# A change to a kernel

A Trainium2 kernel in raw Bass. Each change is traced through the code before it is run; then its result is given, and at the end why.

## The inputs

From the reference program:

~~~python
D_MODEL = 1024
BATCH = 1
SEQ = 256
DEPTH = 2
DEC_BATCH = 8
DEC_SEQ = 4
PAST_LEN = 256
PAGE_SIZE = 128
SSD_EXPAND = 2
D_INNER = SSD_EXPAND * D_MODEL
SSD_HEAD_DIM = 64
SSD_HEADS = D_INNER // SSD_HEAD_DIM
SSD_GROUPS = 8
SSD_HPG = SSD_HEADS // SSD_GROUPS
D_STATE = 128
CONV_WIDTH = 4
CONV_DIM = D_INNER + 2 * SSD_GROUPS * D_STATE
SSD_CHUNK = 128
ATTN_HEAD_DIM = 64
HEADS_PER_GROUP = 4
WINDOWS = (128, 512, 2048)
DILATIONS = (1, 4, 16)
N_DIL_GROUPS = 3
ATTN_HEADS = N_DIL_GROUPS * HEADS_PER_GROUP
ATTN_WIDTH = ATTN_HEADS * ATTN_HEAD_DIM
ATTN_OUT_WIDTH = HEADS_PER_GROUP * ATTN_HEAD_DIM
ATTN_BLOCK = 128
ATTN_SCALE = ATTN_HEAD_DIM ** -0.5
REL_BUCKETS = 32
REL_MAX_DIST = 2048
D_FF = 2816
FFN_RES = 0.5
NORM_EPS = 1e-6
IN_SIZES = (D_INNER, CONV_DIM, SSD_HEADS, ATTN_WIDTH, ATTN_WIDTH, ATTN_WIDTH, D_MODEL, D_MODEL)
IN_WIDTH = D_INNER + CONV_DIM + SSD_HEADS + 3 * ATTN_WIDTH + 2 * D_MODEL
kernel_name = 'hybrid_ssd_dilated_attn_decoder'
~~~

The reference program's inputs, by name, type and shape:

~~~text
x_prompt: float32 [1, 256, 1024]
x_sample: float32 [8, 4, 1024]
cache_kv_w128: float32 [2, 8, 128, 2, 4, 64]
cache_kv_w512: float32 [2, 8, 256, 2, 4, 64]
cache_kv_w2048: float32 [2, 8, 256, 2, 4, 64]
state_conv: float32 [2, 8, 3, 4096]
state_ssm: float32 [2, 8, 32, 64, 128]
rel_bias: float32 [32, 12]
ffn1_norm: float32 [2, 1024]
ffn1_w13: float32 [2, 1024, 5632]
ffn1_w2: float32 [2, 2816, 1024]
mix_norm: float32 [2, 1024]
w_in: float32 [2, 1024, 10528]
conv_w: float32 [2, 4, 4096]
conv_b: float32 [2, 4096]
dt_bias: float32 [2, 32]
a_log: float32 [2, 32]
d_skip: float32 [2, 32]
ssd_norm: float32 [2, 2048]
w_ssd_out: float32 [2, 2048, 1024]
w_attn_out: float32 [2, 256, 1024]
w_o: float32 [2, 1024, 1024]
ffn2_norm: float32 [2, 1024]
ffn2_w13: float32 [2, 1024, 5632]
ffn2_w2: float32 [2, 2816, 1024]
final_norm: float32 [1024]
~~~

## The kernel

This version passes the check below. Parts that the changes do not touch are left out, as marked.

~~~python
from contextlib import ExitStack
import numpy as np
import concourse.bass as bass
from concourse import mybir
F32 = mybir.dt.float32
F32R = mybir.dt.float32r
ALU = mybir.AluOpType
ACT = mybir.ActivationFunctionType
AX = mybir.AxisListType
P = 128
D = 1024
KD = D // P
TP = 256
NB, NT = 8, 4
TS = NB * NT
T = TP + TS
# ... lines 17 to 19 left out
KI = DI // P
CONV = 4096
KC = CONV // P
CW = 4
HEADS = 32
HD = 64
NS = 128
G = 8
HPG = 4
# ... lines 29 to 32 left out
SCALE = HD ** -0.5
# ... lines 34 to 37 left out
C_DT = C_XBC + CONV
C_Q = C_DT + HEADS
C_G = C_Q + 3 * AW
PADDED = CW - 1 + TP + NB * (CW - 1 + NT)
SEQ0 = CW - 1 + TP
RUN = CW - 1 + NT
CONVED = PADDED - (CW - 1)
PITCH = 320
KEYS = (128, 256, 64)
OLD = sum(KEYS)
# ... lines 48 to 53 stand in the diff
OFF_W = RUN * NT
M_W13A = 0
M_W2A = M_W13A + PAIRS_W13
M_QKV = M_W2A + PAIRS_W2
M_XBC = M_QKV + PAIRS_QKV
M_SIDE = M_XBC + PAIRS_XBC
M_G = M_SIDE + PAIRS_SIDE
M_AO = M_G + PAIRS_G
M_SO = M_AO + PAIRS_AO
M_WO = M_SO + PAIRS_SO
# ... lines 64 to 79 left out
assert XBC_START + sum(XBC_KEYS + XBC_SOFTMAX + XBC_VALUES + XBC_PROMPT) == KC
SIDE_TILES = 3 * G
# ... lines 82 to 136 left out
    def __init__(self, sem, per, credit=0):
        self.sem, self.per, self.credit = sem, per, credit
    def at(self, layer, n):
        return layer * self.per + (n + self.credit)
def trunk(nc, x_prompt, x_sample, cache_kv_w128, cache_kv_w512, cache_kv_w2048, state_conv, state_ssm,
          rel_bias, ffn1_norm, ffn1_w13, ffn1_w2, mix_norm, w_in, conv_w, conv_b, dt_bias, a_log,
          d_skip, ssd_norm, w_ssd_out, w_attn_out, w_o, ffn2_norm, ffn2_w13, ffn2_w2, final_norm,
          c_square, c_small, c_pick, c_line, c_line_mask, c_hot, c_mask, c_delta,
          y_prompt, y_sample, kv0_prompt, kv1_prompt, kv2_prompt, conv_prompt, ssm_prompt,
          kv0_sample, kv1_sample, kv2_sample, conv_sample, ssm_sample):
    DEPTH = w_in.shape[0]
# ... lines 148 to 153 stand in the diff
    def place(name, shape, dt=F32, at=None):
        size = 4 * int(np.prod(shape[1:]))
        size += -size % 32
        if at is None:
            at = cursor[0]
            cursor[0] += size
        assert at + size <= 229344, (name, at + size)
        return nc.alloc_sbuf_tensor_at(name, shape, dt, offset=at)
    raw = [place(f"w_raw{s}", [P, UNIT]) for s in range(2)]
    w_hi = [place(f"w_hi{s}", [P, UNIT], F32R) for s in range(2)]
# ... lines 164 to 173 left out
    attn_at = cursor[0]
    attn = place("attn", [P, 2, T])
    silu_z = place("silu_z", [P, 2, T], at=attn_at)
# ... lines 177 to 181 left out
    ident, ones, tri, sgt = (square[:, n, :] for n in range(4))
    tri_sel_s, sel_s, tri_s, sgt_s = (small[:, 0:TS + NB], small[:, TS:TS + NB], small[:, 0:TS],
                                      small[:, TS + NB:2 * TS + NB])
    sgt_4 = small[:, 2 * TS + NB:]
    vec_a = place("vec_a", [P, P])
    vec_b = place("vec_b", [80, P])
    conv_wt = place("conv_wt", [P, CW * KC])
    vecs = place("vecs", [P, 80])
    V_CONVB, V_F1, V_MIX, V_F2, V_SSD, V_FIN = 0, 32, 40, 48, 56, 72
    rows3 = place("rows3", [P, 3, HEADS])
    a_head = place("a_head", [P, HEADS])
    skip = place("skip", [P, KI])
    eps = place("eps", [P, 1])
# ... lines 195 to 200 stand in the diff
    dt_w = [place(f"dt_w{n}", [P, 3, HEADS]) for n in range(3)]
    to_end = place("to_end", [P, 4, HEADS])
    F_AT = cursor[0]
    flat = place("flat", [P, KC, PITCH])
    h_hi = place("h_hi", [P, KF, T], F32R, at=F_AT)
    gates = flat[:, KI:2 * KI, 0:T]
    R1 = cursor[0]
    cursor[0] += 39168
    h_lo = place("h_lo", [P, KF, T], F32R, at=R1)
    qkv = place("qkv", [P, 18, T], at=R1)
    conv_in = place("conv_in", [NB * (CW - 1), CONV], at=R1 + 20736)
    kv_p = place("kv_p", [P, 2, NG, 2, 256], at=R1 + 20736)
    kv_s = place("kv_s", [TS, NG, 2, 256], at=R1 + 20736 + 12288)
    conv_out = place("conv_out", [27, CONV], at=R1)
    y_hi = place("y_hi", [P, KI, T], F32R, at=R1)
    y_lo = place("y_lo", [P, KI, T], F32R, at=R1 + 4 * KI * T)
    R2 = cursor[0]
    class Plan:
        def __init__(self, at):
            self.now = at
        def __call__(self, name, shape, dt=F32):
            size = 4 * int(np.prod(shape[1:]))
            size += -size % 32
            at, self.now = self.now, self.now + size
            return place(name, shape, dt, at=at)
    r = Plan(R2)
    x_in = r("x_in", [P, 2, D])
    xs_in = r("xs_in", [TS, D])
    rf = Plan(R1 + 4 * KF * T)
    lines = rf("lines", [HPG, NG, W_LINE])
    line_mask = rf("line_mask", [HPG, NG, W_LINE])
    rf = Plan(F_AT + 4 * KF * T)
# ... lines 233 to 238 left out
    r = Plan(R2)
# ... lines 240 to 246 left out
    r = Plan(R2)
    kv_in = [r(f"kv_in{n}", [P, 4, 256]) for n in range(KV_BUFS)]
    sc_s = place("sc_s", [P, OLD + NEW], at=r.now)
    k_t = [r(f"k_t{n}", [P, 2, OLD]) for n in range(2)]
    st = place("st", [P, 4, P], at=ao_at)
    st_new = place("st_new", [TS, NG, P], at=ao_at + 4 * 4 * P)
    stat_s = [r(f"stat_s{n}", [P, 1]) for n in range(3)]
    r = Plan(R2)
    sc_p = [r(f"sc_p{n}", [P, NG, 2 * P]) for n in range(2)]
    pt_p = [r(f"pt_p{n}", [P, NG, 2, P]) for n in range(2)]
    stat_p = [[r(f"stat_p{n}_{m}", [P, 1]) for m in range(3)] for n in range(2)]
    acc = place("acc", [P, 2, PADDED], at=R1 + 4 * 12 * T)
    tails = place("tails", [P, KC, 9, CW - 1], at=R1 + 16384)
    assert 4 * KC * 27 + 16384 <= 4 * 18 * T
# ... lines 261 to 289 stand in the diff
    print_free = 229344 - cursor[0]
    assert print_free > 24000
    ps = nc.alloc_psum_tensor("ps", [P, 8, 512], F32)
    with ExitStack() as ctx:
        def sem(name, per, credit=0):
            return Signal(ctx.enter_context(nc.semaphore(name)), per, credit)
        settled = sem("settled", 0)
        const_in = sem("const_in", 0)
        x_in_ready = sem("x_in_ready", 0)
        start_in = sem("start_in", 0)
# ... lines 300 to 322 left out
        u_hi_ready = sem("u_hi_ready", 3 * 4)
        u_ready = sem("u_ready", 3 * 4)
        silu_ready = sem("silu_ready", 2 * PAIRS_W13)
        h_ready = sem("h_ready", 2 * PAIRS_W13)
        conv_state_in = sem("conv_state_in", 16)
        conv_state_turned = sem("conv_state_turned", 1)
        conv_state_ready = sem("conv_state_ready", 1)
        dt_turned = sem("dt_turned", 1)
        dt_exp_asked = sem("dt_exp_asked", 1)
        dt_exp_ready = sem("dt_exp_ready", 1)
# ... lines 333 to 338 stand in the diff
        q_diag_ready = sem("q_diag_ready", 1)
        cache_in = [sem(f"cache_in{n}", 16 * 3 * 2 * NB // KV_BUFS) for n in range(KV_BUFS)]
        k_turned = sem("k_turned", NB)
        k_t_ready = sem("k_t_ready", NB)
        v_used = sem("v_used", NB)
        scores_t_ready = sem("scores_t_ready", 1)
        st_ready = sem("st_ready", 1)
        sc_s_product = sem("sc_s_product", 1)
        max_s_ready = sem("max_s_ready", 1)
        exp_s_ready = sem("exp_s_ready", 1)
# ... lines 349 to 352 left out
        o_s_copied = sem("o_s_copied", 1)
# ... lines 354 to 359 left out
        pt_p_ready = sem("pt_p_ready", 8)
        o_p_ready = sem("o_p_ready", 8)
        attn_ready = sem("attn_ready", 1)
        xbc_first = sem("xbc_first", XBC_UNITS)
        xbc_taken = sem("xbc_taken", KC)
        conv_ready = sem("conv_ready", XBC_UNITS)
        xbc_ready = sem("xbc_ready", XBC_UNITS)
        tails_ready = sem("tails_ready", XBC_UNITS)
        tails_turned = sem("tails_turned", 8)
        tails_copied = sem("tails_copied", 8)
# ... lines 370 to 380 stand in the diff
        h_mid_product = sem("h_mid_product", G)
        h_mid_ready = sem("h_mid_ready", G)
        y_product = sem("y_product", G)
        y_read = sem("y_read", G)
        h_end_ready = sem("h_end_ready", G)
        h_end_out = sem("h_end_out", 16 * G)
        h0_in = [sem(f"h0_in{n}", 16 * len(range(n, KI, 3))) for n in range(3)]
        h0_turned = sem("h0_turned", KI)
        h0_t_ready = sem("h0_t_ready", KI)
        h0_product = sem("h0_product", KI)
        state_product = sem("state_product", G)
        state_read = sem("state_read", 4 * G)
        h_new_ready = sem("h_new_ready", G)
# ... lines 394 to 396 left out
        silu_z_ready = sem("silu_z_ready", G)
        z_used = sem("z_used", G)
# ... lines 399 to 412 left out
        TILE_B, TILE_C = KI, KI + G
# ... lines 414 to 416 left out
        def wait(eng, signal, layer, n):
            eng.wait_ge(signal.sem, signal.at(layer, n))
        def settle(eng):
            eng.sem_inc(settled.sem, 1)
        @block.sync
        def _(sp):
            def unit(s, m, dst, src):
                sp.wait_ge(lo_ready[s].sem, m + 1)
                settle(sp)
# ... lines 426 to 441 left out
            with sp.Fori(0, DEPTH) as l:
                sp.wait_ge(vec_turned.sem, l + 1)
                settle(sp)
# ... lines 445 to 454 left out
                settle(sp)
                for n, v in enumerate((dt_bias, a_log, d_skip)):
                    sp.dma_start(rows3[:, n, :], v[bass.ds(l, 1)].broadcast_to((P, HEADS)))\
# ... lines 458 to 469 left out
                settle(sp)
# ... lines 471 to 473 left out
                def cache(n):
# ... lines 475 to 481 left out
                    settle(sp)
# ... lines 483 to 507 left out
                        xbc(n)
                        n += 1
                tiles += sum(XBC_SOFTMAX)
                for count in XBC_VALUES:
                    while n < min(tiles // 2 + 4, XBC_UNITS):
                        xbc(n)
                        n += 1
                    if b < 2 * NB:
                        cache(b)
                        b += 1
                    tiles += count
# ... lines 519 to 524 stand in the diff
                         columns(w_in, l, (C_G if gate else C_Z) + 256 * j))
                def states(t):
                    if t >= 3:
                        wait(sp, h_new_out[t % 3], l, 16 * (t // 3))
# ... lines 529 to 541 stand in the diff
                        if n < 2 * PAIRS_SIDE:
                            side(n)
                        else:
                            j = n - 2 * PAIRS_SIDE + G // 2
                            unit(n % 2, m + (M_SIDE + n // 2), raw[n % 2][:].rearrange("p (k n) -> p k n", k=KD),
                                 columns(w_in, l, C_G + 256 * j))
                rows(m + M_AO, w_attn_out, l, 0, 1)
                with sp.Fori(0, PAIRS_SO) as i:
                    rows(m + (M_SO + i), w_ssd_out, l, i * 512)
                with sp.Fori(0, PAIRS_WO) as i:
# ... lines 552 to 565 left out
        def _(act):
# ... lines 567 to 569 left out
            def high_unit(s, m):
                act.wait_ge(raw_in[s].sem, m * 16 + 16)
                act.wait_ge(unit_done[s].sem, m + 1)
                act.activation(w_hi[s][:], raw[s][:], ACT.Copy).then_inc(hi_ready[s].sem, 1)
            def norm(l, n, ready, m):
# ... lines 575 to 583 left out
                for part in range(4):
                    tiles = slice(2 * part, 2 * part + 2)
                    wait(act, normed_part, l, 4 * n - 3 + part)
                    act.activation(u_hi[:, tiles], full[:, tiles], ACT.Copy).then_inc(u_hi_ready.sem, 1)
# ... lines 588 to 607 left out
            with act.Fori(0, DEPTH) as l:
# ... lines 609 to 615 left out
                act.activation(dt_fm[:, 0:TP], ps[0:HEADS, 0, 0:TP], ACT.Copy)
                act.activation(dt_fm[:, TP:].rearrange("p (j c) -> p j c", j=4),
                               ps[0:HEADS, 0, TP:T].unsqueeze(1).broadcast_to((HEADS, 4, TS)), ACT.Copy)\
# ... lines 619 to 621 left out
                act.activation(qkv[:, 0:2, :], ps[:, 2:4, 0:T], ACT.Copy).then_inc(evac[1].sem, 1)
                with act.Fori(1, PAIRS_QKV) as i:
                    for s in range(2):
                        high_unit(s, m + (M_QKV + 1 + i))
                        act.wait_ge(unit_done[s].sem, m + (M_QKV + 2 + i))
                        act.activation(qkv[:, bass.ds(i * 4 + (2 * s - 2), 2), :], ps[:, 2 * s:2 * s + 2, 0:T],
                                       ACT.Copy).then_inc(evac[s].sem, 1)
                def xbc_silu(n):
                    wait(act, conv_ready, l, n + 1)
                    tiles = slice(2 * n, 2 * n + 2)
                    act.activation(flat[:, tiles, 0:TP], acc[:, :, 0:TP], ACT.Silu)
                    act.activation(flat[:, tiles, TP:T].rearrange("p t (b c) -> p t b c", c=NT),
                                   acc[:, :, SEQ0:PADDED].rearrange("p t (b c) -> p t b c", c=RUN)
                                   [:, :, :, 0:NT], ACT.Silu).then_inc(xbc_ready.sem, 1)
                def xbc(q):
# ... lines 637 to 641 left out
                    act.activation(flat[:, q, SEQ0:PADDED].rearrange("p (b c) -> p b c", c=RUN)[:, :, CW - 1:],
                                   ps[:, bank, TP:T].rearrange("p (b c) -> p b c", c=NT), ACT.Copy)
                    act.activation(flat[:, q, CW - 1:SEQ0], ps[:, bank, 0:TP], ACT.Copy).then_inc(xbc_taken.sem, 1)
                    if q % 2:
                        high_unit(n % 2, m + (M_XBC + n // 2 + 1))
                        if n:
                            xbc_silu(n - 1)
                    return q + 1
                wait(act, dt_exp_asked, l, 1)
                act.activation(dt_w[0][:], dt_w[1][:], ACT.Exp)
                act.activation(a_head[:], rows3[:, 1, :], ACT.Exp).then_inc(dt_exp_ready.sem, 1)
                q = 0
# ... lines 654 to 661 stand in the diff
                    act.activation(k_t[b % 2][:, 1, :], ps[:, 5 + 2 * (b % 2), 0:OLD], ACT.Copy)\
                        .then_inc(k_t_ready.sem, 1)
                key_tiles(0)
                for b in range(NB):
                    if b + 1 < NB:
                        key_tiles(b + 1)
                    for _ in range(XBC_KEYS[b]):
                        q = xbc(q)
                wait(act, scores_t_ready, l, 1)
                act.activation(st[:, 0:3, :], ps[:, 0, 0:3 * P].rearrange("p (k c) -> p k c", k=3), ACT.Copy)
                act.activation(st[0:64, 3, :], ps[0:64, 0, 3 * P:4 * P], ACT.Copy)
                act.activation(st_new[:], ps[0:TS, 1, 0:3 * P].rearrange("p (k c) -> p k c", k=3), ACT.Copy)\
# ... lines 674 to 677 left out
                act.activation(sc_s[:], sc_s[:], ACT.Exp, bias=stat_s[0][:], accum_out=stat_s[1][:])\
# ... lines 679 to 682 left out
                act.activation(st[:, 0:3, :], ps[:, 4, 0:3 * P].rearrange("p (k c) -> p k c", k=3), ACT.Copy)
                act.activation(st[0:64, 3, :], ps[0:64, 4, 3 * P:4 * P], ACT.Copy)
                act.activation(st_new[:], ps[0:TS, 5, 0:3 * P].rearrange("p (k c) -> p k c", k=3), ACT.Copy)\
# ... lines 686 to 688 left out
                def exponentials(n):
                    k = n % 2 + 1
                    wait(act, max_p_ready, l, n + 1)
                    act.activation(sc_p[n % 2][:, :, 0:k * P], sc_p[n % 2][:, :, 0:k * P], ACT.Exp,
# ... lines 693 to 695 left out
                for n in range(2 * HPG):
# ... lines 697 to 699 left out
                    act.activation(pt_p[n % 2][:, :, 0:k, :].rearrange("p g k c -> p k g c"), src[:, 0:k],
                                   ACT.Copy).then_inc(pt_p_ready.sem, 1)
# ... lines 702 to 707 left out
                for n in range(8):
                    wait(act, tails_turned, l, n + 1)
                    act.activation(conv_out[:, n * 512:(n + 1) * 512], ps[0:27, n, :], ACT.Copy)\
                        .then_inc(tails_copied.sem, 1)
                def side(q):
# ... lines 713 to 716 left out
                    else:
                        wait(act, side_first, l, n + 1)
                    if not gate and not half and j:
                        wait(act, z_used, l, j)
                    dst = gates[:, 2 * j + half, :] if gate else silu_z[:, half, :]
                    act.activation(dst, ps[:, SIDE_BANK, 0:T], ACT.Copy).then_inc(side_taken.sem, 1)
                    if half and not gate:
                        act.drain()
                        act.activation(silu_z[:], silu_z[:], ACT.Silu).then_inc(silu_z_ready.sem, 1)
                def side_high(q):
# ... lines 727 to 743 stand in the diff
                    for n in range(2):
                        last = act.activation(b_diag[:, n, :], ps[:, 7, 256:384], ACT.Copy, scale=pick[:, n:n + 1])
                    last.then_inc(b_ready.sem, 1)
                    if g and g % 2 == 0:
                        side_high(3 * g - 1)
                    side(3 * g)
                    wait(act, h_mid_product, l, g + 1)
                    act.activation(h_mid[:], ps[:, 7, 0:256], ACT.Copy).then_inc(h_mid_ready.sem, 1)
                    if g % 2:
                        side_high(3 * g)
# ... lines 754 to 756 left out
                    act.activation(h_end[:], ps[:, 7, 256:512].rearrange("p (t n) -> p t n", t=2), ACT.Copy)\
                        .then_inc(h_end_ready.sem, 1)
                    for t in range(2):
                        wait(act, h0_turned, l, 2 * g + t + 1)
                        act.activation(h0_t[:], ps[:, 4:6, :].rearrange("p k (b c) -> p (k b) c", c=P), ACT.Copy)\
# ... lines 762 to 765 left out
                side_high(3 * G - 1)
                wait(act, z_used, l, G)
                for n in (3, 2, 1, 0):
# ... lines 769 to 771 left out
                    act.activation(y_sq[:, 4 * n:4 * n + 4, :], flat[:, 4 * n:4 * n + 4, 0:T], ACT.Square)\
# ... lines 773 to 796 left out
            for c in range(2):
                last = act.activation(y_out[:, c, :].rearrange("p (k c) -> p k c", k=2),
                                      ps[:, 2 * c:2 * c + 2, :], ACT.Copy)
            last.then_inc(end_copied.sem, 1)
        @block.vector
        def _(dve):
            def low_unit(s, m):
                dve.wait_ge(hi_ready[s].sem, m + 1)
                dve.tensor_tensor(w_lo[s][:], raw[s][:], w_hi[s][:].bitcast(F32), ALU.subtract)\
# ... lines 806 to 809 left out
            def split(hi, lo, src):
# ... lines 811 to 813 left out
                return dve.tensor_tensor(lo, src, hi.bitcast(F32), ALU.subtract)
# ... lines 815 to 820 left out
            def norm(l, n, gain):
                def low_part(part):
                    tiles = slice(2 * part, 2 * part + 2)
                    wait(dve, u_hi_ready, l, 4 * n - 3 + part)
                    dve.tensor_tensor(u_lo[:, tiles], full[:, tiles], u_hi[:, tiles].bitcast(F32), ALU.subtract)\
# ... lines 826 to 869 left out
            with dve.Fori(0, DEPTH) as l:
# ... lines 871 to 884 left out
                bias3 = rows3[:, 0, :].unsqueeze(1).broadcast_to((P, 3, HEADS))
                dve.tensor_copy(dt_raw[:], ps[:, 4, 0:3 * HEADS].rearrange("p (c h) -> p c h", c=3))
                for half in range(2):
                    h = slice(64 * half, 64 * half + 64)
# ... lines 889 to 915 left out
                dve.scalar_tensor_tensor(out=da[:], in0=dt[:], scalar=-1.0,
                                         in1=a_head[:].unsqueeze(1).broadcast_to((P, 3, HEADS)),
                                         op0=ALU.mult, op1=ALU.mult).then_inc(da_ready.sem, 1)
                for half in range(2):
                    h = slice(64 * half, 64 * half + 64)
                    last = dve.tensor_copy(q_diag[h, :, :, NT * half:NT * half + NT],
                                           qkv[h, 0:6, TP:T].rearrange("p t (b q) -> p t b q", q=NT))
                last.then_inc(q_diag_ready.sem, 1)
                wait(dve, conv_state_turned, l, 1)
                dve.memset(flat[:, :, 0:CW - 1], 0.0)
                for t in range(0, KC, 16):
                    last = dve.tensor_copy(flat[:, t:t + 16, SEQ0:PADDED].rearrange("p t (b c) -> p t b c", c=RUN)
# ... lines 928 to 938 left out
                def xbc(n):
# ... lines 940 to 942 left out
                    dve.tensor_copy(tails[:, 2 * n:2 * n + 2], flat[:, 2 * n:2 * n + 2, TP:TP + 9 * RUN]
# ... lines 944 to 947 left out
                    for w in range(CW):
                        for t in range(2):
                            tile = 2 * n + t
                            src, dst = flat[:, tile, w:w + CONVED], acc[:, t, 0:CONVED]
# ... lines 952 to 968 left out
                dve.drain()
                dve.tensor_reduce(stat_s[2][:], sc_s[:], AX.X, ALU.max)
                dve.drain()
                dve.tensor_scalar(stat_s[0][:], stat_s[2][:], -1.0, None, ALU.mult).then_inc(max_s_ready.sem, 1)
                wait(dve, exp_s_ready, l, 1)
                dve.reciprocal(stat_s[2][:], stat_s[1][:])
                dve.drain()
                dve.tensor_scalar(sc_s[:], sc_s[:], stat_s[2][:], None, ALU.mult).then_inc(p_s_ready.sem, 1)
                done = (XBC_START + sum(XBC_KEYS)) // 2
                left = sum(XBC_PROMPT) // 2 + 1
# ... lines 979 to 984 stand in the diff
                        src = ps[h, 6 + pair, 0:64].rearrange("p (b c) -> p b c", b=NB)
                        last = dve.tensor_copy(attn[h, pair, TP:T].rearrange("p (b q) -> p b q", q=NT),
                                               src[:, :, NT * half:NT * half + NT])
                last.then_inc(o_s_copied.sem, 1)
                wait(dve, bias_in, 0, 16 * 12)
                def scores(n):
                    i, c, k = n // 2, n % 2, n % 2 + 1
                    bias = bias_p[:].rearrange("p (g i) c -> p g i c", g=NG)[:, :, i, (1 - c) * P:]
                    wait(dve, sc_p_product, l, n + 1)
                    dve.scalar_tensor_tensor(out=sc_p[n % 2][:, 0:2, 0:k * P],
# ... lines 995 to 1011 left out
                def outputs(n):
                    i, c = n // 2, n % 2
                    h = slice(64 * (i % 2), 64 * (i % 2) + 64)
# ... lines 1015 to 1023 left out
                    if n >= 1:
                        outputs(n - 1)
                    if n % 2 and n < 2 * HPG - 1:
                        xbc(XBC_UNITS - left + n // 2)
                outputs(2 * HPG - 1)
                split(ao_hi[:], ao_lo[:], attn[:]).then_inc(attn_ready.sem, 1)
                xbc(XBC_UNITS - 1)
                wait(dve, to_end_ready, l, 1)
                wait(dve, kv_out, l, 16 * 6)
                def times_z(g):
                    wait(dve, silu_z_ready, l, g + 1)
# ... lines 1035 to 1059 stand in the diff
                for g in range(G):
                    heads = slice(HPG * g, HPG * g + HPG)
                    wait(dve, ssd_turned, l, g + 1)
                    if g:
                        wait(dve, state_product, l, g)
                    for c in range(2):
                        dve.tensor_tensor(xdt[:, c, :].rearrange("p (h e) -> p h e", h=HPG),
                                          ps[:, c, 0:256].rearrange("p (h e) -> p h e", h=HPG),
                                          dt[:, c, heads].unsqueeze(2).broadcast_to((P, HPG, HD)), ALU.mult)
                        dve.tensor_tensor(cbm[:, c, :], ps[:, 3, c * P:(c + 1) * P], tri, ALU.mult)
                    dve.tensor_tensor(xdt_s[:].rearrange("p (h e) -> p h e", h=HPG),
                                      ps[:, 1, 256:512].rearrange("p (h e) -> p h e", h=HPG),
                                      dt[:, 2, heads].unsqueeze(2).broadcast_to((P, HPG, HD)), ALU.mult)
                    dve.tensor_tensor(cbm_s[:], ps[0:TS, 3, 256:256 + TS], tri_s, ALU.mult)
                    dve.drain()
                    for n, c in ((0, 0), (1, 1), (2, 0)):
                        dve.tensor_tensor(xdte[:, n, :].rearrange("p (h e) -> p h e", h=HPG),
                                          xdt[:, c, :].rearrange("p (h e) -> p h e", h=HPG),
                                          to_end[:, n, heads].unsqueeze(2).broadcast_to((P, HPG, HD)), ALU.mult)
                    dve.tensor_tensor(xdte_s[:].rearrange("p (h e) -> p h e", h=HPG),
                                      xdt_s[:].rearrange("p (h e) -> p h e", h=HPG),
                                      to_end[:, 3, heads].unsqueeze(2).broadcast_to((P, HPG, HD)), ALU.mult)\
# ... lines 1082 to 1085 left out
                    for c in range(2):
                        dve.tensor_tensor(dec[c][:], dec[c][:], cbm[:, c, :].unsqueeze(1).broadcast_to((P, HPG, P)),
                                          ALU.mult)
                    wait(dve, e_ready, l, g + 1)
                    dve.tensor_tensor(dec_s[:], dec_s[:], cbm_s[:].unsqueeze(1).broadcast_to((TS, HPG, TS)), ALU.mult)\
# ... lines 1091 to 1095 left out
                    dve.tensor_tensor(off_t[:], off, e_off[:], ALU.mult)
# ... lines 1097 to 1099 left out
                    for t in range(2):
                        tile = 2 * g + t
                        d_t = skip[:, tile:tile + 1]
                        dve.scalar_tensor_tensor(out=flat[:, tile, 0:P], in0=flat[:, tile, 0:P], scalar=d_t,
                                                 in1=ps[:, 0, t * P:(t + 1) * P], op0=ALU.mult, op1=ALU.add)
                        dve.scalar_tensor_tensor(out=flat[:, tile, P:TP], in0=flat[:, tile, P:TP], scalar=d_t,
# ... lines 1106 to 1108 left out
                    if g + 1 < G:
# ... lines 1110 to 1114 left out
                    dve.tensor_tensor(off_s[:], old, e_s[:, :, 0:TS], ALU.mult)
# ... lines 1116 to 1118 left out
                    for t in range(2):
                        tile = 2 * g + t
                        last = dve.scalar_tensor_tensor(out=flat[:, tile, TP:T], in0=flat[:, tile, TP:T],
# ... lines 1122 to 1125 left out
                    for j in range(4):
                        for t in range(2):
                            tile = 2 * g + t
                            for b in (2 * j, 2 * j + 1):
                                at = t * 256 + b % 2 * NS
                                last = dve.scalar_tensor_tensor(out=h0[tile % 3][:, b, :], in0=h0[tile % 3][:, b, :],
                                                                scalar=e_s[:, t, TS + b:TS + b + 1],
                                                                in1=ps[:, 4 + j, at:at + NS], op0=ALU.mult,
                                                                op1=ALU.add)
                        last.then_inc(state_read.sem, 1)
                    dve.drain().then_inc(h_new_ready.sem, 1)
                side_low(3 * G - 1)
                dve.drain().then_inc(rows_used.sem, 1)
                times_z(G - 1)
                wait(dve, y_rms_ready, l, 1)
                wait(dve, conv_done_out, l, 32)
                wait(dve, h_end_out, l, 16 * G)
                for n in range(PAIRS_SO):
                    tiles = slice(4 * n, 4 * n + 4)
                    dve.reciprocal(y_rms[:, 2 * n:2 * n + 2], y_rms[:, 2 * n:2 * n + 2])
                    dve.drain()
                    for t in range(4 * n, 4 * n + 4):
                        dve.scalar_tensor_tensor(out=flat[:, t, 0:T], in0=flat[:, t, 0:T],
                                                 scalar=vecs[:, V_SSD + t:V_SSD + t + 1], in1=y_rms[:, t // 2, :],
                                                 op0=ALU.mult, op1=ALU.mult)
                    split(y_hi[:, tiles], y_lo[:, tiles], flat[:, tiles, 0:T]).then_inc(y_ready.sem, 1)
# ... lines 1152 to 1162 left out
                for n in range(2 * PAIRS_WO):
                    tiles = slice(2 * n, 2 * n + 2)
# ... lines 1165 to 1177 left out
        def _(pool):
            def low_unit(s, m):
                pool.wait_ge(hi_ready[s].sem, m + 1)
                pool.tensor_tensor(w_lo[s][:], raw[s][:], w_hi[s][:].bitcast(F32), ALU.subtract)\
# ... lines 1182 to 1190 left out
            for g in range(NG):
                last = pool.tensor_tensor(rel_q[:, g], delta[:], rel4[:, 4 * g:4 * g + 4].unsqueeze(1).unsqueeze(3)
                                          .broadcast_to((P, NB, HPG, NT)), ALU.mult)
# ... lines 1194 to 1205 left out
            with pool.Fori(0, DEPTH) as l:
# ... lines 1207 to 1222 left out
                for g in range(G):
# ... lines 1224 to 1238 left out
        def _(pe):
# ... lines 1240 to 1255 left out
            def panels(l, m0, e0, n, norm=None):
                settle(pe)
# ... lines 1258 to 1325 left out
            for k in range(KD):
                for c in range(2):
                    turn(ps[:, k, c * P:(c + 1) * P], x_in[:, c, k * P:(k + 1) * P])
                last = turn(ps[:, k, TP:T], xs_in[:, k * P:(k + 1) * P])
# ... lines 1330 to 1343 left out
            with pe.Fori(0, DEPTH) as l:
# ... lines 1345 to 1367 left out
                settle(pe)
                for c in range(2):
                    turn(ps[:, 4, c * HEADS:(c + 1) * HEADS], dt_fm[:, c * P:(c + 1) * P])
                turn(ps[:, 4, 2 * HEADS:3 * HEADS], dt_fm[:, TP:]).then_inc(dt_turned.sem, 1)
# ... lines 1372 to 1378 left out
                        last = product(ps[:, XBC_BANK + q % 2, 0:T], s, k * 256 + q % 2 * P, u_hi[:, k, :],
                                       u_lo[:, k, :], k == 0, k == KD - 1)
                    last.then_inc(unit_done[s].sem if q % 2 else xbc_first.sem, 1)
                    return q + 1
                wait(pe, conv_state_in, l, 16)
                settle(pe)
                for t in range(KC):
                    last = turn(ps[:, t // 16, (t % 16) * 24:(t % 16 + 1) * 24], conv_in[:, t * P:(t + 1) * P])
                last.then_inc(conv_state_turned.sem, 1)
                q = 0
# ... lines 1389 to 1394 stand in the diff
                pe.matmul(ps[:, 4, 192:224], ones, da[:, 1, :], start=False, stop=True)
                pe.matmul(ps[:, 4, 224:256], sgt_4, da[0:TS, 2, :], start=True, stop=True)\
                    .then_inc(to_end_product.sem, 1)
                wait(pe, conv_state_ready, l, 1)
                for n in range(9):
                    g, c = n // 3, n % 3
                    if n >= 4:
                        wait(pe, kv_copied, l, n - 3)
                    cols = slice(c * P, (c + 1) * P) if c < 2 else slice(TP, T)
                    for kv in range(2):
# ... lines 1405 to 1438 left out
                for g in range(NG):
                    for pair in range(2):
                        tile = 2 * g + pair
                        out = ps[0:TS, 1, g * P:(g + 1) * P].rearrange("p (b x c) -> p b x c", b=NB, x=2)
                        last = pe.matmul(out[:, :, pair, :], qkv[:, 6 + tile, TP:T], q_diag[:, tile], start=True,
# ... lines 1444 to 1484 left out
                wait(pe, o_s_copied, l, 1)
                def scores(n):
# ... lines 1487 to 1489 left out
                    half = slice(64 * (i % 2), 64 * (i % 2) + 64)
# ... lines 1491 to 1496 left out
                def mix(n):
# ... lines 1498 to 1506 left out
                    half = slice(64 * (i % 2), 64 * (i % 2) + 64)
                    for g in range(NG):
                        for kt in range(k):
                            last = pe.matmul(ps[half, 6 + n % 2, 0:P], kv_p[:, kt, g, 1, i * HD:(i + 1) * HD],
# ... lines 1511 to 1540 left out
                wait(pe, xbc_ready, l, XBC_UNITS)
                wait(pe, tails_copied, l, 8)
                for g in range(G):
                    fb, fc = flat[:, TILE_B + g, :], flat[:, TILE_C + g, :]
                    if g:
                        wait(pe, y_read, l, g)
                    for c in range(2):
                        for t in range(2):
                            turn(ps[:, c, t * P:(t + 1) * P], flat[:, 2 * g + t, c * P:(c + 1) * P])
                    for c in range(3):
# ... lines 1551 to 1574 stand in the diff
                        turn(ps[:, 7, c * P:(c + 1) * P], fb[:, c * P:(c + 1) * P])
                    turn(ps[:, 7, 256:384], four[:, 2].rearrange("p j c -> p (j c)")).then_inc(b_turned.sem, 1)
                    filled = fill(filled, 8)
                    wait(pe, xdt_ready, l, g + 1)
                    wait(pe, b_ready, l, g + 1)
                    pe.matmul(ps[:, 7, 0:256], b_tm[:, 0, :], xdte[:, 0, :], start=True, stop=True)\
                        .then_inc(h_mid_product.sem, 1)
                    wait(pe, m_ready, l, g + 1)
                    for c in range(2):
                        for h in range(HPG):
                            half = slice(64 * (h % 2), 64 * (h % 2) + 64)
                            at = c * 256 + (h // 2) * P
                            pe.matmul(ps[half, 0, at:at + P], xdt[:, c, h * HD:(h + 1) * HD], dec[c][:, h, :],
                                      start=True, stop=True)
                    for h in range(HPG):
                        half = slice(64 * (h % 2), 64 * (h % 2) + 64)
                        at = 320 + (h // 2) * TS
                        pe.matmul(ps[half, 3, at:at + TS], xdt_s[0:TS, h * HD:(h + 1) * HD], dec_s[:, h, :], start=True,
                                  stop=True)
                    wait(pe, h_mid_ready, l, g + 1)
                    for t in range(2):
                        pe.matmul(ps[:, 1, t * P:(t + 1) * P], h_mid[:, t * P:(t + 1) * P], fc[:, P:TP], start=True,
# ... lines 1597 to 1602 left out
                    for t in range(2):
# ... lines 1604 to 1610 left out
                        for b in range(NB):
                            at = 384 + t * TS + b * NT
                            last = pe.matmul(ps[:, 3, at:at + OFF_W], h0_t[:, b, :],
                                             fc[:, TP + b * NT:TP + b * NT + OFF_W], start=True, stop=True)
                        last.then_inc(h0_product.sem, 1)
                    wait(pe, h_end_ready, l, g + 1)
                    for t in range(2):
                        for j in range(4):
                            rows_j = slice(TS * j, TS * j + TS)
# ... lines 1620 to 1623 left out
                wait(pe, y_read, l, G)
                wait(pe, state_read, l, 4 * G)
# ... lines 1626 to 1658 left out
            for k in range(KD):
                last = turn(ps[0:TS, 5 + k // 4, (k % 4) * P:(k % 4 + 1) * P], full[:, k, TP:T])
# ... lines 1661 to 1665 left out
def _outs(depth):
    return [(1, TP, D), (NB, NT, D),
            (depth, 1, 128, 2, 4, HD), (depth, 1, 256, 2, 4, HD), (depth, 1, 256, 2, 4, HD),
            (depth, 1, CW - 1, CONV), (depth, 1, HEADS, HD, NS),
            (depth, NB, NT, 2, 4, HD), (depth, NB, NT, 2, 4, HD), (depth, NB, NT, 2, 4, HD),
            (depth, NB, CW - 1, CONV), (depth, NB, HEADS, HD, NS)]
def build(nc, inputs):
# ... lines 1673 to 1675 left out
    for name, a in given.items():
        arrays[f"in_{name}_dram"] = a
        args.append(nc.dram_tensor(f"in_{name}_dram", a.shape, mybir.dt.from_np(a.dtype), kind="ExternalInput").ap())
    outs = _outs(given["w_in"].shape[0])
    for i, shape in enumerate(outs):
        args.append(nc.dram_tensor(f"out_{i}_dram", shape, F32, kind="ExternalOutput").ap())
# ... lines 1682 to 1690 left out
~~~

## The check

Each version is built for the chip and then run in the instruction-level simulator with its race detector on. The run must end, and the outputs must be finite and agree with the reference within bounds. A version can fail by a data race, a semaphore race, a deadlock, NaN or inf, wrong values, a read of memory that it has not written, or a refusal by the build. The simulator fills memory that was never written with NaN and refuses most reads of bytes that still belong to an earlier tile.

## Change 1, to the kernel above

~~~diff
--- before.py
+++ after.py
@@ -48,6 +48,8 @@
 NEW = NG * TS
 KV_BUFS = 4
 W_LINE = 384
+CS_W = TP + TS + NB
+E_W = P + TS + NB
 UNIT = 2048
 PAIRS_W13, PAIRS_W2, PAIRS_QKV, PAIRS_XBC, PAIRS_SIDE, PAIRS_G = 11, 6, 5, 8, 6, 2
 PAIRS_SO, PAIRS_AO, PAIRS_WO = 4, 1, 2
@@ -148,6 +150,7 @@
     kv_prompt = (kv0_prompt, kv1_prompt, kv2_prompt)
     kv_sample = (kv0_sample, kv1_sample, kv2_sample)
     lines_dram = nc.dram_tensor("bias_lines", (NG * HPG, W_LINE), F32, kind="Internal").ap()
+    decay_dram = nc.dram_tensor("decay_sums", (HEADS, CS_W), F32, kind="Internal").ap()
     SKEWED = P * (W_LINE + 1)
     skewed = nc.dram_tensor("bias_skewed", (NG * HPG, SKEWED), F32, kind="Internal").ap()
     cursor = [16512]
@@ -195,6 +198,8 @@
     warm = place("warm", [P, 1])
     q_diag = place("q_diag", [P, 2 * NG, NB, 2 * NT])
     dt_fm = place("dt_fm", [HEADS, TP + P], at=attn_at)
+    sums_fm = place("sums_fm", [HEADS, CS_W], at=attn_at)
+    sums_tm = place("sums_tm", [P, 3, HEADS])
     dt_raw = place("dt_raw", [P, 3, HEADS])
     dt = place("dt", [P, 3, HEADS])
     da = place("da", [P, 3, HEADS])
@@ -261,29 +266,30 @@
     r = Plan(R2)
     h0 = [r(f"h0_{n}", [P, NB, NS]) for n in range(3)]
     h0_t = r("h0_t", [P, NB, P])
-    a_tri = [r(f"a_tri{n}", [P, HPG, P]) for n in range(2)]
-    xdt = r("xdt", [P, 2, 256])
-    cbm = r("cbm", [P, 2, P])
+    sums = r("sums", [P, HPG, 2, P])
+    e_sums = [r(f"e_sums{n}", [P, 2, E_W]) for n in range(2)]
+    sums_s = r("sums_s", [TS, HPG, TS + NB])
+    r = Plan(R1 + 33024)
+    dec = [r(f"dec{n}", [P, HPG, P]) for n in range(2)]
+    four = r("four", [P, 3, 4, TS])
+    dec_s = r("dec_s", [TS, HPG, TS])
+    assert r.now <= R2
     r = Plan(R1 + 16384)
-    dec = [r(f"dec{n}", [P, HPG, P]) for n in range(2)]
     b_tm = r("b_tm", [P, 2, NS])
     xdte = r("xdte", [P, 3, 256])
     e_off = r("e_off", [P, 2, P])
-    a_exp = r("a_exp", [P, 256])
+    xdt = r("xdt", [P, 2, 256])
+    cbm = r("cbm", [P, 2, P])
     h_mid = r("h_mid", [P, 256])
     off_t = r("off_t", [P, 2, P])
     h_end = r("h_end", [P, 2, NS])
     xdt_s = r("xdt_s", [P, 256])
     xdte_s = r("xdte_s", [P, 256])
     b_diag = r("b_diag", [P, 2, NS])
-    four = r("four", [P, 3, 4, TS])
     cbm_s = r("cbm_s", [TS, TS])
-    a_tri_s = r("a_tri_s", [TS, HPG, TS])
-    dec_s = r("dec_s", [TS, HPG, TS])
-    a_exp_s = r("a_exp_s", [TS, 256])
     e_s = r("e_s", [P, 2, TS + NB])
     off_s = r("off_s", [P, 2, TS])
-    assert r.now <= R2, r.now - R2
+    assert r.now <= R1 + 33024, r.now - R1
     y_sq = place("y_sq", [P, KI, T], at=R2 + 4 * 1152)
     y_rms = place("y_rms", [P, G, T], at=R2 + 4 * 4 * T)
     merged = place("merged", [P, KD, T], at=R2)
@@ -333,6 +339,8 @@
         da_ready = sem("da_ready", 1)
         to_end_product = sem("to_end_product", 1)
         to_end_ready = sem("to_end_ready", 1)
+        sums_ready = sem("sums_ready", 1)
+        sums_out = sem("sums_out", 16)
         kv_turned = sem("kv_turned", 9)
         kv_copied = sem("kv_copied", 9)
         kv_out = sem("kv_out", 16 * 6)
@@ -370,11 +378,11 @@
         conv_done_out = sem("conv_done_out", 32)
         ssd_turned = sem("ssd_turned", G)
         b_ready = sem("b_ready", G)
-        a_tri_ready = sem("a_tri_ready", G)
+        sums_in = sem("sums_in", 64 * G)
+        seg_ready = sem("seg_ready", G)
+        four_ready = sem("four_ready", G)
         b_turned = sem("b_turned", G)
-        seg_product = sem("seg_product", G)
         dec_ready = sem("dec_ready", G)
-        e_product = sem("e_product", G)
         e_ready = sem("e_ready", G)
         xdt_ready = sem("xdt_ready", G)
         m_ready = sem("m_ready", G)
@@ -519,6 +527,23 @@
                 while n < XBC_UNITS:
                     xbc(n)
                     n += 1
+                def decay_sums(g):
+                    if g:
+                        wait(sp, seg_ready, l, g)
+                    else:
+                        wait(sp, sums_out, l, 16)
+                        wait(sp, o_s_copied, l, 1)
+                    settle(sp)
+                    heads = slice(HPG * g, HPG * g + HPG)
+                    sp.dma_start(sums[:].rearrange("p h c l -> p h (c l)"),
+                                 decay_dram[heads, 0:TP].unsqueeze(0).broadcast_to((P, HPG, TP)))\
+                        .then_inc(sums_in.sem, 16)
+                    sp.dma_start(sums_s[:], decay_dram[heads, TP:].unsqueeze(0).broadcast_to((TS, HPG, TS + NB)))\
+                        .then_inc(sums_in.sem, 16)
+                    for j in range(2):
+                        sp.dma_start(e_sums[g % 2][64 * j:64 * j + 64],
+                                     decay_dram[heads, P:].rearrange("(t j) c -> j t c", j=2)[j:j + 1]
+                                     .broadcast_to((64, 2, E_W))).then_inc(sums_in.sem, 16)
                 def side(n):
                     gate, j = side_unit(n)
                     unit(n % 2, m + (M_SIDE + n // 2), raw[n % 2][:].rearrange("p (k n) -> p k n", k=KD),
@@ -529,13 +554,17 @@
                     settle(sp)
                     src = state_ssm[bass.ds(l, 1), :, 2 * t:2 * t + 2].rearrange("a b h p n -> (a h p) b n")
                     sp.dma_start(h0[t % 3][:], src).then_inc(h0_in[t % 3].sem, 16)
+                decay_sums(0)
                 for n in range(4):
                     side(n)
                 wait(sp, tails_turned, l, 8)
                 wait(sp, xbc_ready, l, XBC_UNITS)
                 for t in range(3):
                     states(t)
+                decay_sums(1)
                 for g in range(G):
+                    if g + 2 < G:
+                        decay_sums(g + 2)
                     for t in range(2 * g + 3, min(2 * g + 5, KI)):
                         states(t)
                     for n in range(3 * g // 2 + 4, (3 * g + 3) // 2 + 4):
@@ -654,8 +683,13 @@
                 for _ in range(XBC_START):
                     q = xbc(q)
                 wait(act, to_end_product, l, 1)
+                act.activation(sums_fm[:], ps[0:HEADS, 7, 0:CS_W], ACT.Copy).then_inc(sums_ready.sem, 1)
+                act.activation(sums_tm[:, 0:2, :], ps[:, 4, 256:320].rearrange("p (c h) -> p c h", c=2), ACT.Copy)
+                act.activation(sums_tm[0:TS, 2, :], ps[0:TS, 4, 320:352], ACT.Copy)
                 act.activation(to_end[:], ps[:, 4, 128:256].rearrange("p (c h) -> p c h", c=4), ACT.Exp)\
                     .then_inc(to_end_ready.sem, 1)
+                wait(act, sums_ready, l, 1)
+                act.dma_start(decay_dram, sums_fm[:]).then_inc(sums_out.sem, 16)
                 def key_tiles(b):
                     wait(act, k_turned, l, b + 1)
                     act.activation(k_t[b % 2][:, 0, :], ps[:, 4 + 2 * (b % 2), 0:OLD], ACT.Copy)
@@ -727,17 +761,16 @@
                     high_unit(q // 2 % 2, m + (M_SIDE + q // 4 + 1))
                 wait(act, kv_out, l, 16 * 6)
                 for g in range(G):
-                    wait(act, seg_product, l, g + 1)
+                    wait(act, seg_ready, l, g + 1)
                     for c in range(2):
-                        last = act.activation(dec[c][:], ps[:, 4 + c, :].rearrange("p (h c) -> p h c", h=HPG), ACT.Exp)
+                        last = act.activation(dec[c][:], dec[c][:], ACT.Exp)
                     last.then_inc(dec_ready.sem, 1)
-                    wait(act, e_product, l, g + 1)
-                    act.activation(dec_s[:], ps[0:TS, 6, 336:464].rearrange("p (h c) -> p h c", h=HPG), ACT.Exp)
-                    act.activation(e_off[:], ps[:, 6, 0:256].rearrange("p (t c) -> p t c", t=2), ACT.Exp)
+                    act.activation(dec_s[:], dec_s[:], ACT.Exp)
+                    wait(act, sums_in, l, 64 * (g + 1))
+                    act.activation(e_off[:], e_sums[g % 2][:, :, 0:P], ACT.Exp)
                     if g:
                         wait(act, state_read, l, 4 * g)
-                    act.activation(e_s[:], ps[:, 6, 256:336].rearrange("p (t c) -> p t c", t=2), ACT.Exp)\
-                        .then_inc(e_ready.sem, 1)
+                    act.activation(e_s[:], e_sums[g % 2][:, :, P:], ACT.Exp).then_inc(e_ready.sem, 1)
                     wait(act, b_turned, l, g + 1)
                     for c in range(2):
                         act.activation(b_tm[:, c, :], ps[:, 7, c * P:(c + 1) * P], ACT.Copy)
@@ -979,6 +1012,7 @@
                 for n in range(done, XBC_UNITS - left):
                     xbc(n)
                 wait(dve, o_s_ready, l, 1)
+                wait(dve, sums_out, l, 16)
                 for pair in range(2):
                     for half in range(2):
                         h = slice(64 * half, 64 * half + 64)
@@ -1035,25 +1069,24 @@
                     rows_y = flat[:, 2 * g:2 * g + 2, 0:T]
                     dve.tensor_tensor(rows_y, rows_y, silu_z[:], ALU.mult).then_inc(z_used.sem, 1)
                 def decays(g):
-                    heads = slice(HPG * g, HPG * g + HPG)
                     if g == 0:
                         wait(dve, xbc_ready, l, XBC_UNITS)
                     else:
                         wait(dve, b_turned, l, g)
+                    dve.tensor_copy(four[:, 0:2], flat[:, 2 * g:2 * g + 2, TP:T].unsqueeze(2).broadcast_to((P, 2, 4, TS)))
+                    dve.tensor_copy(four[:, 2], flat[:, TILE_B + g, TP:T].unsqueeze(1).broadcast_to((P, 4, TS)))\
+                        .then_inc(four_ready.sem, 1)
+                    wait(dve, sums_in, l, 64 * (g + 1))
                     for c in range(2):
                         for h in range(HPG):
-                            dve.tensor_scalar(a_tri[c][:, h, :], tri, da[:, c, HPG * g + h:HPG * g + h + 1], None,
-                                              ALU.mult)
-                    dve.tensor_copy(four[:, 0:2], flat[:, 2 * g:2 * g + 2, TP:T].unsqueeze(2).broadcast_to((P, 2, 4, TS)))
-                    dve.tensor_copy(four[:, 2], flat[:, TILE_B + g, TP:T].unsqueeze(1).broadcast_to((P, 4, TS)))
+                            dve.tensor_scalar(dec[c][:, h, :], sums[:, h, c, :],
+                                              sums_tm[:, c, HPG * g + h:HPG * g + h + 1], 0.0,
+                                              ALU.subtract, ALU.min)
                     for h in range(HPG):
-                        dve.tensor_scalar(a_tri_s[:, h, :], tri_s, da[0:TS, 2, HPG * g + h:HPG * g + h + 1], None,
-                                          ALU.mult)
-                    dve.tensor_copy(a_exp[:].rearrange("p (h e) -> p h e", h=HPG),
-                                    da[:, 1, heads].unsqueeze(2).broadcast_to((P, HPG, HD)))
-                    dve.tensor_copy(a_exp_s[:].rearrange("p (h e) -> p h e", h=HPG),
-                                    da[0:TS, 2, heads].unsqueeze(2).broadcast_to((TS, HPG, HD)))\
-                        .then_inc(a_tri_ready.sem, 1)
+                        last = dve.tensor_scalar(dec_s[:, h, :], sums_s[:, h, 0:TS],
+                                                 sums_tm[0:TS, 2, HPG * g + h:HPG * g + h + 1], 0.0,
+                                                 ALU.subtract, ALU.min)
+                    last.then_inc(seg_ready.sem, 1)
                 def side_low(q):
                     low_unit(q // 2 % 2, m + (M_SIDE + q // 4 + 1))
                 decays(0)
@@ -1389,6 +1422,11 @@
                 for _ in range(XBC_START):
                     q = xbc(q)
                 wait(pe, da_ready, l, 1)
+                for c in range(2):
+                    pe.matmul(ps[0:HEADS, 7, c * P:(c + 1) * P], da[:, c, :], tri, start=True, stop=True)
+                pe.matmul(ps[0:HEADS, 7, TP:CS_W], da[0:TS, 2, :], tri_sel_s, start=True, stop=True)
+                pe.matmul(ps[:, 4, 256:320], tri, da[:, 0:2, :].rearrange("p c h -> p (c h)"), start=True, stop=True)
+                pe.matmul(ps[0:TS, 4, 320:352], tri_s, da[0:TS, 2, :], start=True, stop=True)
                 pe.matmul(ps[:, 4, 128:160], sgt, da[:, 0, :], start=True, stop=True)
                 pe.matmul(ps[:, 4, 160:192], sgt, da[:, 1, :], start=True, stop=True)
                 pe.matmul(ps[:, 4, 192:224], sgt, da[:, 0, :], start=True, stop=False)
@@ -1551,24 +1589,10 @@
                         cols = slice(c * P, (c + 1) * P) if c < 2 else slice(TP, T)
                         n = P if c < 2 else TS
                         pe.matmul(ps[0:n, 3, c * P:c * P + n], fb[:, cols], fc[:, cols], start=True, stop=True)
-                    wait(pe, a_tri_ready, l, g + 1)
+                    wait(pe, four_ready, l, g + 1)
                     for t in range(2):
                         last = turn(ps[:, 1, 256 + t * P:256 + (t + 1) * P], four[:, t].rearrange("p j c -> p (j c)"))
                     last.then_inc(ssd_turned.sem, 1)
-                    if g:
-                        wait(pe, state_read, l, 4 * g - 2)
-                    for c in range(2):
-                        last = pe.matmul(ps[:, 4 + c, :], sgt, a_tri[c][:].rearrange("p h c -> p (h c)"), start=True,
-                                         stop=True)
-                    last.then_inc(seg_product.sem, 1)
-                    if g:
-                        wait(pe, state_read, l, 4 * g - 1)
-                    for t in range(2):
-                        pe.matmul(ps[:, 6, t * P:(t + 1) * P], a_exp[:, t * P:(t + 1) * P], tri, start=True, stop=True)
-                        pe.matmul(ps[:, 6, 256 + t * 40:256 + (t + 1) * 40], a_exp_s[:, t * P:(t + 1) * P],
-                                  tri_sel_s, start=True, stop=True)
-                    pe.matmul(ps[0:TS, 6, 336:464], sgt_s, a_tri_s[:].rearrange("p h c -> p (h c)"), start=True,
-                              stop=True).then_inc(e_product.sem, 1)
                     if g:
                         wait(pe, state_read, l, 4 * g)
                     for c in range(2):
~~~

### Trace

1. Hunks in order.
 - Constants `CS_W` = 256+32+8 = 296, `E_W` = 128+40 = 168.
 - DRAM scratch `decay_sums` [32, 296].
 - `sums_fm` over `attn_at`; `sums_tm` (384 B, persistent).
 - R2 plan: `a_tri`, `xdt`, `cbm` leave; `sums`, `e_sums[2]`, `sums_s` enter. `dec`, `four`, `dec_s` move to R1+33024; `xdt`, `cbm` move to R1+16384.
 - Semaphores: `sums_ready`, `sums_out`, `sums_in` (64 per group), `seg_ready`, `four_ready` in; `a_tri_ready`, `seg_product`, `e_product` out.
 - SP: `decay_sums(g)`. ACT: copies from banks 7 and 4, a DMA, Exp from SBUF.
 - DVE: wait on `sums_out`; `decays` subtracts sums. PE: four new matmuls into banks 7 and 4; the per-group segment matmuls go.

2. Space. R1+33024: `dec` 2×2048, `four` 1536, `dec_s` 512 = 6144, ending at 39168 = R2, so `r.now <= R2` holds exactly. R1+16384: 1024+3072+1024+2048+1024+1024+1024+1024+1024+1024+1024+128+320+256 = 15040, ending at 31424, below 33024. R2: 16384 + 4096 + 2×1344 + 640 = 23808, below the 24000 that `print_free` must exceed. Whether 384 more persistent bytes keep `print_free > 24000` depends on left-out placements; that total cannot be formed.

3. Does DVE write `dec` and `four` too early? R1+33024 is `kv_s` (12288+20736 = 33024). Before `decays(0)` DVE executes `wait(dve, kv_out, l, 16 * 6)`, and `o_s_ready` was met after the sample outputs. `tails` ends at 16384+3456 = 19840, and `acc` at 14208+2520 = 16728, so neither touches these bytes. Closed.

4. Can ACT's first `e_off` write now outrun the PE gate that `e_product` gave? `e_off` lies at 20480 to 21504, past `tails`, over `kv_p` (from 20736). ACT waits `kv_out`, and `seg_ready` 1 follows DVE's `outputs(2 * HPG - 1)`, which uses PE's last `mix`. `e_s` at 30848 is covered the same way.

5. `decay_sums(0)` writes R2+16384 to 23808 during the prompt attention. Earlier tenants in this layer are `k_t` (16384 to 23552), `sc_s` and `stat_s` (23552 to 23648), all finished before `o_s_copied`, which SP awaits. The prompt's `sc_p`, `pt_p`, `stat_p` end at 12480. No overlap.

6. `sums_fm` shares bytes with `dt_fm` and `attn`. ACT writes it after `to_end_product`, which follows `da_ready`, hence `dt_turned`. The DMA reads it after `sums_ready`; DVE's first `attn` write now follows `wait(dve, sums_out, l, 16)`. Next layer's write to `decay_dram` follows ACT's own wait for 64·8 on `sums_in`. Ordered.

7. PSUM. Bank 4 takes new columns 256:352, beside 128:256. Their starts come before the two-matmul group at 192:224, whose start and continuation stay adjacent, so the zero-region clearing that the Trainium skill describes under PSUM harms no open sum; data is not cleared. ACT reads 256:352 before `to_end`'s increment, so the old release still covers bank 4.

8. Bank 7 receives `ps[0:HEADS, 7, 0:CS_W]`; ACT reads it after `to_end_product`. PE goes on to the K/V turns, whose first four trips wait on no copy. Their banks are in left-out lines. The wait on `conv_state_ready` suggests banks 0 and 1; the others are not shown. If bank 7 were among them, trip 3 could collide with ACT. The printed lines do not show it. The key turns for odd `b` use banks 6 and 7, after ACT's copy in program order if their hidden wait is `to_end_ready`.

9. Values. `da` as stationary with `tri` gives [head, l]; `tri` as stationary gives [l, head]. `dec` = min(cs_l − cs_s, 0): `da` is negative, so kept entries (l ≥ s) are ≤ 0, and the others are masked by `cbm`. For samples, `tri_s` masks `cbm_s`. `e_sums` row 64j, slot t takes head 2t+j, the same as the old `a_exp` layout of 64 rows per head. Columns 0:128 are chunk 1, 128:168 are sample sums and totals. CS_W − P = 168 = E_W, so DMA shapes match. `sums_tm[:, 2]` is written and read on 0:TS only. DVE reads it after `to_end_ready`. All bytes read are written.

10. `sums_in` with four DMAs. Does 64(g+1) mean all four landed? `decay_sums(g+1)` waits `seg_ready` g+1, which DVE raises only after `wait(dve, sums_in, l, 64 * (g + 1))`. So no later DMA can lend increments: at g=0 the four alone reach 64; at g=7 they reach 512. The DMA page's warning about shared counts in flight does not bite.

11. `e_sums[0]` is refilled for g=2 after `seg_ready` 2. `decays(1)` belongs under `if g + 1 < G:`, after DVE's `wait(dve, e_ready, l, g + 1)`; ACT's `e_off` read precedes `e_s` on a queue the skill calls strict FIFO. The call itself is left out, but the position fits. `sums` is read only by DVE before `seg_ready`.

12. Does `decays(g+1)` overwrite `dec` while PE reads it? `b_turned` comes before the M matmuls, so that wait does not suffice. DVE has, however, already read `ps[:, 0, ...]`, the product of `dec`, under the `y_product` stage before that point; the `dec_s` matmuls precede PE's off-diagonal matmuls of the same stage. `four` is covered by `b_turned`. The M product orders it.

13. Removed waits `state_read` 4g−2 and 4g−1 guarded banks 4 to 6 for the deleted matmuls. The kept `wait(pe, state_read, l, 4 * g)` stands before the bank 7 turns and the later `h0` turns into 4:6. ACT's `e_s` keeps its own `state_read` wait.

14. Deadlock. SP now withholds `side(0)` until `o_s_copied`. ACT needs `side(0)` at q=29 (unit 14's follow-up). `xbc(XBC_UNITS - left + n // 2)` for n=1,3,5 plus the last gives `left` = 4, so only q ≤ 25 precede the prompt phase; q=29 is inside it, past `o_s_copied`. No cycle.

15. Main loop. SP trip 0 waits `seg_ready` 2 (DVE trip 0), before states 3 and 4; DVE trip 0 needs states 0 and 1 only, and its `decays(1)` uses `decay_sums(1)`. Trip 3: `decay_sums(5)` precedes `side(9)`, which waits for the low part of unit 7, made at q=11 in trip 4; trip 4's `decays(5)` already has its data. Trip 5 calls `decay_sums(7)`, the last. Progress holds.

16. Engine legality: `tensor_scalar` has one SBUF tensor and an fp32 pointer; DMAs use DRAM and SBUF only; PSUM goes through ACT. ACT's DMA has no `settle`, but waits on `sums_ready`, which the producing activation raises.

17. Nothing printed breaks. The riskiest access is bank 7's sums against the K/V turns, with hidden bank numbers; second is the hidden `print_free`. The `dec` rewrite is closed by DVE's prior wait on `y_product`, ahead of its read of bank 0. The forecast is a pass.

Verdict before the run: it passes the check (chance of passing: 75 in 100).

### Result

The version passed the check. It also gave the right result on a Trainium2 chip.

## Why change 1 passed

A near version failed with a data race:

~~~text
RaceCondition: Single-core race (core 0)
WRITE(dec0_148) without proper synchronization with prior op READ(tails_139) which is PE instruction #3255, but this WRITE is only synchronized with PE instructions through #3254.
Prior Instruction I-6460 :  PE Matmult wait:S[attn_ready]>=R[PE_tmp_5142] out=[dt.float32@ps_set:[[4096, 27], [1, 128]]] in=[dt.float32@square_66_set:[[512, 128], [1, 128]], dt.float32@tails_139_set:[[864, 128], [1, 27]]] start_tensor_calc=True stop_tensor_calc=True is_transpose=True tile_size=(128, 32) tile_position=(0, 0) 
[cut]
~~~

From that version to this one:

~~~diff
--- before.py
+++ after.py
@@ -270,6 +270,10 @@
     e_sums = [r(f"e_sums{n}", [P, 2, E_W]) for n in range(2)]
     sums_s = r("sums_s", [TS, HPG, TS + NB])
+    r = Plan(R1 + 33024)
+    dec = [r(f"dec{n}", [P, HPG, P]) for n in range(2)]
+    four = r("four", [P, 3, 4, TS])
+    dec_s = r("dec_s", [TS, HPG, TS])
+    assert r.now <= R2
     r = Plan(R1 + 16384)
-    dec = [r(f"dec{n}", [P, HPG, P]) for n in range(2)]
     b_tm = r("b_tm", [P, 2, NS])
     xdte = r("xdte", [P, 3, 256])
@@ -283,10 +287,8 @@
     xdte_s = r("xdte_s", [P, 256])
     b_diag = r("b_diag", [P, 2, NS])
-    four = r("four", [P, 3, 4, TS])
     cbm_s = r("cbm_s", [TS, TS])
-    dec_s = r("dec_s", [TS, HPG, TS])
     e_s = r("e_s", [P, 2, TS + NB])
     off_s = r("off_s", [P, 2, TS])
-    assert r.now <= R2, r.now - R2
+    assert r.now <= R1 + 33024, r.now - R1
     y_sq = place("y_sq", [P, KI, T], at=R2 + 4 * 1152)
     y_rms = place("y_rms", [P, G, T], at=R2 + 4 * 4 * T)
~~~

The riskiest spot is the first write of `dec`. Before the change, ACT wrote `dec` only after `seg_product`, which PE raised after its `tails` turns. Now DVE writes it in `decays(0)`, after `xbc_ready`, `kv_out` and `sums_in`, and none of these follows those turns.

`tails` holds R1+16384 to R1+19840 (4·32·27 = 3456 bytes). In the near version `dec` starts at the same `Plan(R1 + 16384)` and covers 4096 bytes, to 20480. The message names the pair: the write to `dec0` is ordered only through PE #3254, while #3255, a transpose of `tails` waiting on `attn_ready`, still reads.

This version places `dec` with `r = Plan(R1 + 33024)`. Those 6144 bytes are the old `kv_s`, released for DVE by `wait(dve, kv_out, l, 16 * 6)` and `o_s_ready`. What now overlaps `tails` is `b_tm` and `xdte`. ACT writes `b_tm` after `b_turned` and DVE writes `xdte` after `ssd_turned`; PE raises both after `wait(pe, tails_copied, l, 8)`. `e_off`, which lost its PE gate, begins at 20480.

The deciding rule, that reused bytes need an ordering after every earlier reader, comes from the message and the code. The near version on a chip: not run.

The trace in hindsight. Step 3 decided it: it set `dec` at R1+33024 clear of `tails` and named `kv_out`. Step 4 added that `e_off` lies "past `tails`". Step 3 is false in "`acc` at 14208+2520": the base is 4·12·288 = 13824, so `acc` ends at 16344, not 16728, just below `tails`; its conclusion stands. Step 1 counts "four new matmuls": the four new `pe.matmul` lines issue five, since the first stands in a loop over two `c`. The range 23552 to 23648 in step 5 holds only `stat_s`; `sc_s` is placed at R2+16384 and lies over `k_t`, and the step's conclusion stands. That `b_tm` and `xdte` lie over `tails` was not examined.

Steps 2, 8, 11, 12 and 14 rest partly on left-out lines. The run settles the `print_free` assertion in step 2 and, for the simulator, step 8's bank 7 doubt; on the chip only the right result is known.

To carry over. When a buffer's first write moves to another engine and the PE product that used to precede it goes away, list every earlier tenant of its bytes and check that the new writer's waits follow each tenant's last read.
